# A change to a kernel

A Trainium2 kernel in raw Bass for eight cores. Each change is traced through the code before it is run; then its result is given, and at the end why.

## The reference

~~~python
import math
import jax, jax.numpy as jnp
from jax import lax
import numpy as np
D_MODEL = 1024
BATCH = 8
SEQ = 4096
DEPTH = 2
N_HEADS = 8
HEAD_DIM = 64
V_DIM = 2 * HEAD_DIM
ATTN_WIDTH = N_HEADS * 2 * HEAD_DIM
C_CONV = D_MODEL
CONV_K = 31
D_FF = 256 * ((8 * D_MODEL // 3 + 255) // 256)
Q_BLOCK = 128
EPS = 1e-6
IN_COLS = 2 * C_CONV + 3 * ATTN_WIDTH + 2 * D_MODEL
SPLIT_POINTS = [2 * C_CONV,
                2 * C_CONV + ATTN_WIDTH,
                2 * C_CONV + 2 * ATTN_WIDTH,
                2 * C_CONV + 3 * ATTN_WIDTH,
                2 * C_CONV + 3 * ATTN_WIDTH + D_MODEL]
kernel_name = "hybrid_conformer_conv_diff_attn_macaron"
def rms_norm(x, g):
    xf = x.astype(jnp.float32)
    y = xf * lax.rsqrt(jnp.mean(xf * xf, axis=-1, keepdims=True) + EPS)
    return (y * g.astype(jnp.float32)).astype(x.dtype)
def layer_norm(x, g, b):
    xf = x.astype(jnp.float32)
    mu = jnp.mean(xf, axis=-1, keepdims=True)
    xc = xf - mu
    var = jnp.mean(xc * xc, axis=-1, keepdims=True)
    y = xc * lax.rsqrt(var + EPS) * g.astype(jnp.float32) + b.astype(jnp.float32)
    return y.astype(x.dtype)
def swiglu_ffn(h, w_in, w_out):
    a, b = jnp.split(h @ w_in, 2, axis=-1)
    return (jax.nn.silu(a) * b) @ w_out
def conv_module(u_pre, dw, dw_b, ln_g, ln_b, w_out):
    a, gte = jnp.split(u_pre, 2, axis=-1)
    u = a * jax.nn.sigmoid(gte)
    y = lax.conv_general_dilated(
        u, dw[:, None, :].astype(u.dtype), window_strides=(1,),
        padding=[(CONV_K - 1, 0)], dimension_numbers=("NWC", "WIO", "NWC"),
        feature_group_count=u.shape[-1]) + dw_b
    y = jax.nn.silu(layer_norm(y, ln_g, ln_b))
    return y @ w_out
def diff_attention(q, k, v, q_norm, k_norm, lam_q, lam_k, subln, w_o, lambda_init):
    B, T, _ = q.shape
    q = q.reshape(B, T, N_HEADS, 2, HEAD_DIM)
    k = k.reshape(B, T, N_HEADS, 2, HEAD_DIM)
    v = v.reshape(B, T, N_HEADS, V_DIM)
    q = rms_norm(q, q_norm) * (HEAD_DIM ** -0.5)
    k = rms_norm(k, k_norm)
    lq = lam_q.astype(jnp.float32)
    lk = lam_k.astype(jnp.float32)
    lam = (jnp.exp(jnp.sum(lq[0] * lk[0])) - jnp.exp(jnp.sum(lq[1] * lk[1]))
           + lambda_init)
    outs = []
    for i in range(T // Q_BLOCK):
        start = i * Q_BLOCK
        L = start + Q_BLOCK
        qb = q[:, start:L]
        kb = k[:, :L]
        vb = v[:, :L]
        s = jnp.einsum("bqhcd,bkhcd->bhcqk", qb, kb).astype(jnp.float32)
        q_pos = start + jnp.arange(Q_BLOCK)[:, None]
        k_pos = jnp.arange(L)[None, :]
        s = jnp.where(k_pos <= q_pos, s, -jnp.inf)
        p = jax.nn.softmax(s, axis=-1)
        w = p[:, :, 0] - lam * p[:, :, 1]
        outs.append(jnp.einsum("bhqk,bkhe->bqhe", w.astype(vb.dtype), vb))
    o = jnp.concatenate(outs, axis=1)
    o = rms_norm(o, subln) * (1.0 - lambda_init)
    return o.reshape(B, T, ATTN_WIDTH) @ w_o
def setup_inputs(seed: int = 0) -> dict:
    key = jax.random.key(seed)
    ks = jax.random.split(key, 24)
    f32 = jnp.float32
    def w(k, shape, fan_in):
        return jax.random.normal(k, shape, f32) * (fan_in ** -0.5)
    def gain(k, shape):
        return 1.0 + 0.02 * jax.random.normal(k, shape, f32)
    def bias(k, shape):
        return 0.02 * jax.random.normal(k, shape, f32)
    return {
        "x": jax.random.normal(ks[0], (BATCH, SEQ, D_MODEL), f32),
        "ffn1_norm": gain(ks[1], (DEPTH, D_MODEL)),
        "ffn1_w_in": w(ks[2], (DEPTH, D_MODEL, 2 * D_FF), D_MODEL),
        "ffn1_w_out": w(ks[3], (DEPTH, D_FF, D_MODEL), D_FF),
        "mix_norm": gain(ks[4], (DEPTH, D_MODEL)),
        "w_in": w(ks[5], (DEPTH, D_MODEL, IN_COLS), D_MODEL),
        "conv_dw": w(ks[6], (DEPTH, CONV_K, C_CONV), CONV_K),
        "conv_dw_b": bias(ks[7], (DEPTH, C_CONV)),
        "conv_ln_g": gain(ks[8], (DEPTH, C_CONV)),
        "conv_ln_b": bias(ks[9], (DEPTH, C_CONV)),
        "conv_w_out": w(ks[10], (DEPTH, C_CONV, D_MODEL), C_CONV),
        "q_norm": gain(ks[11], (DEPTH, HEAD_DIM)),
        "k_norm": gain(ks[12], (DEPTH, HEAD_DIM)),
        "lam_q": 0.1 * jax.random.normal(ks[13], (DEPTH, 2, HEAD_DIM), f32),
        "lam_k": 0.1 * jax.random.normal(ks[14], (DEPTH, 2, HEAD_DIM), f32),
        "attn_subln": gain(ks[15], (DEPTH, V_DIM)),
        "attn_w_out": w(ks[16], (DEPTH, ATTN_WIDTH, D_MODEL), ATTN_WIDTH),
        "w_out": w(ks[17], (DEPTH, D_MODEL, D_MODEL), D_MODEL),
        "ffn2_norm": gain(ks[18], (DEPTH, D_MODEL)),
        "ffn2_w_in": w(ks[19], (DEPTH, D_MODEL, 2 * D_FF), D_MODEL),
        "ffn2_w_out": w(ks[20], (DEPTH, D_FF, D_MODEL), D_FF),
    }
def reference(x, ffn1_norm, ffn1_w_in, ffn1_w_out, mix_norm, w_in, conv_dw, conv_dw_b,
              conv_ln_g, conv_ln_b, conv_w_out, q_norm, k_norm, lam_q, lam_k,
              attn_subln, attn_w_out, w_out, ffn2_norm, ffn2_w_in, ffn2_w_out):
    for l in range(DEPTH):
        lambda_init = 0.8 - 0.6 * math.exp(-0.3 * l)
        x = x + 0.5 * swiglu_ffn(rms_norm(x, ffn1_norm[l]), ffn1_w_in[l], ffn1_w_out[l])
        h = rms_norm(x, mix_norm[l])
        proj = h @ w_in[l]
        u_pre, q, k, v, g_conv, g_attn = jnp.split(proj, SPLIT_POINTS, axis=-1)
        y_conv = conv_module(u_pre, conv_dw[l], conv_dw_b[l], conv_ln_g[l], conv_ln_b[l],
                             conv_w_out[l])
        y_attn = diff_attention(q, k, v, q_norm[l], k_norm[l], lam_q[l], lam_k[l],
                                attn_subln[l], attn_w_out[l], lambda_init)
        merged = jax.nn.sigmoid(g_conv) * y_conv + jax.nn.sigmoid(g_attn) * y_attn
        x = x + merged @ w_out[l]
        x = x + 0.5 * swiglu_ffn(rms_norm(x, ffn2_norm[l]), ffn2_w_in[l], ffn2_w_out[l])
    return x
~~~

## The kernel

This version passes the check below. Parts that the changes do not touch are left out, as marked.

~~~python
import numpy as np
from contextlib import ExitStack
import concourse.bass as bass
import concourse.mybir as mybir
from concourse.bass_utils import run_bass_kernel_spmd
F32 = mybir.dt.float32
BF16 = mybir.dt.bfloat16
AF = mybir.ActivationFunctionType
ALU = mybir.AluOpType
D = 1024
KC = 8
DFF = 2816
MC = 22
T = 512
NH = 8
CK = 31
HALO = CK - 1
EPS = 1e-6
IN_COLS = 7168
N_CORES = 8
NSLOT = 9
SLOT_W = 2048
NPT = 6
NKV = 4
PAIRS_FROM = 99
C_F1 = 0
C_MIX = 8
C_F2 = 16
C_DW = 24
C_DWB = C_DW + 8 * CK
C_LNG = C_DWB + 8
C_LNB = C_LNG + 8
C_QN = C_LNB + 8
C_KN = C_QN + 1
C_SUB = C_KN + 1
C_LQ = C_SUB + 1
C_LK = C_LQ + 128
NCV = C_LK + 128
class Buf:
    __slots__ = ("name", "w", "r")
    def __init__(self, name):
        self.name = name
        self.w = None
        self.r = {}
class DSem:
    __slots__ = ("sem", "count", "last")
    def __init__(self, sem):
        self.sem = sem
        self.count = 0
        self.last = None
class Op:
    __slots__ = ("eng", "fn", "deps", "sig", "sem", "val", "dsem", "ndma")
class Prog:
    ENGS = ("pe", "act", "dve", "pool", "sp")
    def __init__(self):
        self.ops = {e: [] for e in self.ENGS}
        self.dsems = []
    def add(self, eng, fn, reads=(), writes=(), dsem=None, ndma=1):
        op = Op()
        op.eng = eng
        op.fn = fn
        op.dsem = dsem
        op.ndma = ndma
        op.sig = dsem is not None
        op.sem = None
        op.val = 0
        deps = set()
        for b in reads:
            if b.w is not None:
                deps.add(b.w)
        for b in writes:
            if b.w is not None:
                deps.add(b.w)
            for o in b.r.values():
                deps.add(o)
        if dsem is not None and dsem.last is not None:
            deps.add(dsem.last)
        if eng == "pe":
            deps = {d for d in deps if not (d.eng == "pe" and d.dsem is None)}
        op.deps = list(deps)
        for d in op.deps:
            d.sig = True
        rkey = eng if dsem is None else ("dma", id(op))
        for b in reads:
            b.r[rkey] = op
        for b in writes:
            b.w = op
            b.r = {}
        if dsem is not None:
            dsem.last = op
        self.ops[eng].append(op)
        return op
    def emit(self, nc, block, esem):
        for e in self.ENGS:
            cnt = 0
            for op in self.ops[e]:
# ... lines 97 to 100 left out
                elif op.sig:
                    cnt += 1
                    op.sem = esem[e]
                    op.val = cnt
        def run(engine, e, final=None):
            known = {}
            for op in self.ops[e]:
                need = {}
                for d in op.deps:
                    k = id(d.sem)
                    if k not in need or need[k][1] < d.val:
                        need[k] = (d.sem, d.val)
                for k, (sem, val) in need.items():
                    if known.get(k, 0) < val:
                        engine.wait_ge(sem, val)
                        known[k] = val
                res = op.fn(engine)
                if op.dsem is not None:
                    if not isinstance(res, (list, tuple)):
                        res = [res]
                    assert len(res) == op.ndma
                    for ins in res:
                        ins.then_inc(op.dsem.sem, 16)
                elif op.sig:
                    res.then_inc(op.sem, 1)
            if final is not None:
                final(engine)
        def final_sp(engine):
            for ds in self.dsems:
                if ds.count > 0:
                    engine.wait_ge(ds.sem, ds.count)
        @block.tensor
        def _(eng):
            run(eng, "pe")
        @block.scalar
        def _(eng):
            run(eng, "act")
        @block.vector
        def _(eng):
            run(eng, "dve")
        @block.gpsimd
        def _(eng):
            run(eng, "pool")
        @block.sync
        def _(eng):
            run(eng, "sp", final_sp)
def chunk_table():
    out = []
    def cols(name, col, n):
        for c in range(col, col + n, 256):
            out.append((name, c, 256, 0, KC))
    def ffn(w_in, w_out):
        for g in range(MC // 2):
            cols(w_in, 256 * g, 256)
            cols(w_in, DFF + 256 * g, 256)
        for d in range(KC):
            for half in range(2):
                out.append((w_out, 128 * d, 128, 11 * half, 11))
# ... lines 159 to 168 left out
CHUNKS = chunk_table()
CHUNK_ID = {(c[0], c[1], c[3]): k for k, c in enumerate(CHUNKS)}
NCHUNK = len(CHUNKS)
CHUNK_W = [c[2] * c[4] for c in CHUNKS]
CHUNK_O = [sum(CHUNK_W[:k]) for k in range(NCHUNK)]
WTOT = sum(CHUNK_W)
def build_nc(S, depth, dbg=None):
    NT = S // T
    nc = bass.Bass("TRN2", target_bir_lowering=False)
    xT_in = nc.dram_tensor("xT", [D, S], F32, kind="ExternalInput").ap()
    cvec_in = nc.dram_tensor("cvec", [128, depth * NCV], F32, kind="ExternalInput").ap()
    tri_in = nc.dram_tensor("tri", [128, 256], F32, kind="ExternalInput").ap()
    w32 = nc.dram_tensor("w32", [depth, 128, WTOT], F32, kind="ExternalInput").ap()
    w16 = nc.dram_tensor("w16", [depth, 128, WTOT], BF16, kind="Internal").ap()
    yT_out = nc.dram_tensor("yT", [D, S], F32, kind="ExternalOutput").ap()
    xmid = [nc.dram_tensor(f"xmid{l}", [D, S], F32, kind="Internal").ap() for l in range(max(depth - 1, 1))]
    xs = [nc.dram_tensor(f"xs{l}", [D, S], F32, kind="Internal").ap() for l in range(depth)]
    kvs = [nc.dram_tensor(f"kvs{l}", [NH, NT, 128, 2 * T], BF16, kind="Internal").ap() for l in range(depth)]
    P = Prog()
    es = ExitStack()
    bufs = []
    def B(name):
        b = Buf(name)
        bufs.append(b)
        return b
    class Rot:
        def __init__(self, n):
            self.n = n
            self.i = 0
        def next(self):
            k = self.i % self.n
            self.i += 1
            return k
    with es:
        def sb(name, shape, dt):
            return es.enter_context(nc.sbuf_tensor(name, shape, dt))
        def mksem(name):
            return es.enter_context(nc.semaphore(name))
        def dsem(name):
            d = DSem(mksem(name))
            P.dsems.append(d)
            return d
# ... lines 211 to 220 left out
        UW = T + 32
# ... lines 222 to 224 left out
        y_all = sb("y_all", [128, KC, T], F32)
        y_b = [B(f"y{c}") for c in range(KC)]
# ... lines 227 to 233 left out
        rl2 = sb("rl", [128, 2, T], F32)
        rl = [rl2[:, c, :] for c in range(2)]
        rl_b = [B(f"rl{i}") for i in range(2)]
        ob = [sb(f"ob{i}", [128, T], F32) for i in range(2)]
        ob_b = [B(f"ob{i}") for i in range(2)]
        NKN = 4
# ... lines 240 to 249 left out
        NTMP = 6
        tmp = [sb(f"tmp{i}", [128, T], F32) for i in range(NTMP)]
        tmp_b = [B(f"tmp{i}") for i in range(NTMP)]
        NSQ = 3
        sqb = [sb(f"sqb{i}", [128, T], BF16) for i in range(NSQ)]
        sqb_b = [B(f"sqb{i}") for i in range(NSQ)]
        NTB = 3
# ... lines 257 to 279 left out
        const_b = B("consts")
        epsc = sb("epsc", [128, 1], F32)
# ... lines 282 to 287 left out
        psl = es.enter_context(nc.psum_tensor("psm", [128, T], F32))
        psm = es.enter_context(nc.psum_tensor("psl", [128, T], F32))
        pss = [es.enter_context(nc.psum_tensor(f"pss{i}", [128, 2, T], F32)) for i in range(2)]
        pso = es.enter_context(nc.psum_tensor("pso", [128, 2, T], F32))
        ps = [psl[:], psm[:], pss[0][:, 0, :], pss[0][:, 1, :], pss[1][:, 0, :], pss[1][:, 1, :], pso[:, 0, :], pso[:, 1, :]]
        ps_b = [B(f"ps{i}") for i in range(8)]
        MB = 0
        LB = 1
        OB = [6, 7]
        DENSE = [2, 3, 4, 5, 6, 7]
        cast_ds = [dsem(f"cast_ds{i}") for i in range(4)]
        wst_ds = [dsem(f"wst_ds{i}") for i in range(2)]
        def program(order):
# ... lines 301 to 324 left out
            def cvcol(l, col, n=1):
                return cv[:, l * NCV + col: l * NCV + col + n]
# ... lines 327 to 331 left out
            def cast_weights(l, ks, after=()):
                for k in ks:
                    cols = slice(CHUNK_O[k], CHUNK_O[k] + CHUNK_W[k])
                    P.add("pool", lambda e, cols=cols: e.dma_start(out=w16[l, :, cols], in_=w32[l, :, cols]),
                          reads=list(after), writes=[w16_b[l][k]], dsem=cast_ds[cast_rot.next()])
# ... lines 337 to 354 left out
            def wnext(l, name, col, row=0):
                k = CHUNK_ID[(name, col, row)]
                n = len(asked)
                asked.append((l, k))
                nn, rows = CHUNKS[k][2], CHUNKS[k][4]
                sl = held.pop(n) if order is not None else 0
                if stored.pop(n, False):
                    w = CHUNK_W[k]
                    cols = slice(CHUNK_O[k], CHUNK_O[k] + w)
                    P.add("sp", lambda e: e.dma_start(out=w16[l, :, cols], in_=wslot[sl][:, 0:w]),
                          reads=[wslot_b[sl]], writes=[w16_b[l][k]], dsem=wst_ds[wst_rot.next()])
                return wslot[sl][:, 0:nn * rows].rearrange("p (a b) -> p a b", a=rows), wslot_b[sl], sl
            def wdone(*ws):
                for w in ws:
                    load_into(w[2])
            def mm(out, lhsT, rhs, start, stop, reads, writes):
                P.add("pe", lambda e: e.matmul(out, lhsT=lhsT, rhs=rhs, start=start, stop=stop), reads=reads, writes=writes)
            def act(out, in_, func, reads, writes, **kw):
                P.add("act", lambda e: e.activation(out=out, in_=in_, func=func, **kw), reads=reads, writes=writes)
            def stt(out, in0, scalar, in1, op0, op1, reads, writes):
                P.add("dve", lambda e: e.scalar_tensor_tensor(out=out, in0=in0, scalar=scalar, in1=in1, op0=op0, op1=op1),
                      reads=reads, writes=writes)
            def tt(out, in0, in1, op, reads, writes):
                P.add("dve", lambda e: e.tensor_tensor(out=out, in0=in0, in1=in1, op=op), reads=reads, writes=writes)
            def rstd_from_mean(ms, ms_buf):
                k = tmp_rot.next()
                act(tmp[k][:], ms, AF.Ln, [ms_buf, const_b], [tmp_b[k]], bias=epsc[:, 0:1], scale=1.0)
                act(tmp[k][:], tmp[k][:], AF.Exp, [tmp_b[k]], [tmp_b[k]], scale=-0.5)
                return k
            class Norm:
                def __init__(self, xi, bank):
                    self.xi = xi
                    self.bank = bank
                    self.pending = []
                def feed(self, c, lag=2):
                    x, x_b = xbuf[self.xi], xbuf_b[self.xi]
                    k = sq_rot.next()
                    act(sqb[k][:], x[:, c, :], AF.Square, [x_b[c]], [sqb_b[k]])
                    self.pending.append((k, c))
                    self.drain(lag)
                def drain(self, lag):
                    while len(self.pending) > lag:
                        k, c = self.pending.pop(0)
                        mm(ps[self.bank][:], ones_d[:], sqb[k][:], c == 0, c == KC - 1, [sqb_b[k], const_b], [ps_b[self.bank]])
                def steps(self, l, gcol, hi):
                    self.drain(0)
                    x, x_b = xbuf[self.xi], xbuf_b[self.xi]
                    kr = rstd_from_mean(ps[self.bank][:], ps_b[self.bank])
                    for c in range(KC):
                        stt(hbuf[hi][:, c, :], x[:, c, :], cvcol(l, gcol + c), tmp[kr][:], ALU.mult, ALU.mult,
                            [x_b[c], tmp_b[kr], cv_b], [hbuf_b[hi][c]])
                        yield
                def finish(self, l, gcol, hi):
                    run(self.steps(l, gcol, hi))
            is_open = [False]
            ahead = ["a"]
            def chain(bank, lhs, rhs, n, reads, wbuf):
                for c in range(n):
                    mm(ps[bank][:], lhs(c), rhs(c), c == 0, c == n - 1, [wbuf, reads[c]], [ps_b[bank]])
                    is_open[0] = c < n - 1
                    if c < n - 1:
                        yield
            def run(gen):
                for _ in gen:
                    pass
            def ffn_gen(l, which, hi, xi, bank, tanh, post=None, hook=None, middle=None):
                h, h_b = hbuf[hi], hbuf_b[hi]
                x, x_b = xbuf[xi], xbuf_b[xi]
                for g in range(MC // 2):
                    wa = wnext(l, which + "_w_in", 256 * g)
                    wb = wnext(l, which + "_w_in", DFF + 256 * g)
                    for mi in range(2):
                        m = 2 * g + mi
                        cs = slice(128 * mi, 128 * (mi + 1))
                        ba = bank()
                        yield from chain(ba, lambda c: wa[0][:, c, cs], lambda c: h[:, c, :], KC, h_b, wa[1])
                        k = tmp_rot.next()
                        if tanh:
                            act(tmp[k][:], ps[ba][:], AF.Tanh, [ps_b[ba]], [tmp_b[k]], scale=0.5)
                            stt(tmp[k][:], tmp[k][:], 1.0, ps[ba][:], ALU.add, ALU.mult, [tmp_b[k], ps_b[ba]], [tmp_b[k]])
                        else:
                            act(tmp[k][:], ps[ba][:], AF.Silu, [ps_b[ba]], [tmp_b[k]])
                        ahead[0] = "b"
                        yield
                        bb = bank()
                        yield from chain(bb, lambda c: wb[0][:, c, cs], lambda c: h[:, c, :], KC, h_b, wb[1])
                        tt(hid[:, m, :], ps[bb][:], tmp[k][:], ALU.mult, [ps_b[bb], tmp_b[k]], [hid_b[m]])
                        if mi == 1:
                            wdone(wa, wb)
                        if hook is not None:
                            hook(m)
                        ahead[0] = "a" if m + 1 < MC else "o"
                        yield
                if middle is not None:
                    yield from middle()
                for d in range(KC):
                    w2 = [wnext(l, which + "_w_out", 128 * d, 11 * half) for half in range(2)]
                    bk = bank()
                    for m in range(MC):
                        wd = w2[m // 11]
                        mm(ps[bk][:], wd[0][:, m % 11, :], hid[:, m, :], m == 0, m == MC - 1, [wd[1], hid_b[m]], [ps_b[bk]])
                        is_open[0] = m < MC - 1
                        if m < MC - 1:
                            yield
                    wdone(*w2)
                    stt(x[:, d, :], ps[bk][:], 0.25 if tanh else 0.5, x[:, d, :], ALU.mult, ALU.add,
                        [ps_b[bk], x_b[d]], [x_b[d]])
                    if post is not None:
                        post(d)
                    yield
            def dense_bank():
                return DENSE[dense_rot.next()]
            seq = [(l, i) for l in range(depth) for i in range(NT)]
            def x_move(n, c, b, ext, to_ext, bufs_c):
                v = ext.rearrange("(c p) t -> p c t", p=128)[:, c, seq[n][1] * T:(seq[n][1] + 1) * T]
                s_ = xbuf[b][:, c, :]
                P.add("sp", lambda e: e.dma_start(out=v if to_ext else s_, in_=s_ if to_ext else v),
                      reads=[xbuf_b[b][c]] if to_ext else bufs_c, writes=bufs_c if to_ext else [xbuf_b[b][c]], dsem=x_ds[b][c])
            def x_load(n, c):
                l, i = seq[n]
                x_move(n, c, 0, xT_in if l == 0 else xmid[l - 1], False, [xm_b[l - 1][i][c]] if l > 0 else [])
            def x_spill(n, c):
                l, i = seq[n]
                x_move(n, c, 0, xs[l], True, [xs_b[l][i][c]])
            def x_back(n, c):
                l, i = seq[n]
                x_move(n, c, 1, xs[l], False, [xs_b[l][i][c]])
            def x_store(n, c):
                l, i = seq[n]
                x_move(n, c, 1, yT_out if l == depth - 1 else xmid[l], True, [xm_b[l][i][c]])
            def layer_setup(l):
                lam_init = 0.8 - 0.6 * float(np.exp(-0.3 * l))
                P.add("dve", lambda e: e.tensor_single_scalar(out=lay[:, l * 8 + 0:l * 8 + 1], in_=cvcol(l, C_QN), scalar=0.125, op=ALU.mult),
                      reads=[cv_b], writes=[lay_b])
                P.add("dve", lambda e: e.tensor_single_scalar(out=lay[:, l * 8 + 1:l * 8 + 2], in_=cvcol(l, C_SUB), scalar=1.0 - lam_init, op=ALU.mult),
                      reads=[cv_b], writes=[lay_b])
                tt(lamt[:], cvcol(l, C_LQ, 128), cvcol(l, C_LK, 128), ALU.mult, [cv_b], [lamt_b])
                P.add("dve", lambda e: e.reduce_sum(out=lam2[:, 0:2], in_=lamt[:].rearrange("p (a b) -> p a b", a=2),
                                                    axis=mybir.AxisListType.X),
                      reads=[lamt_b], writes=[lam2_b])
                act(lam2[:, 2:4], lam2[:, 0:2], AF.Exp, [lam2_b], [lam2_b])
                stt(lay[:, l * 8 + 2:l * 8 + 3], lam2[:, 3:4], -lam_init, lam2[:, 2:3], ALU.add, ALU.subtract, [lam2_b], [lay_b])
            def conv_gen(l):
                for c0 in range(0, KC, 2):
                    for k in range(CK):
                        for c in (c0, c0 + 1):
                            if k == 0:
                                P.add("dve", lambda e, c=c: e.tensor_scalar(out=y_all[:, c, :], in0=u_all[:, c, 0:T],
                                                                           scalar1=cvcol(l, C_DW + c * CK), scalar2=cvcol(l, C_DWB + c),
                                                                           op0=ALU.mult, op1=ALU.add),
                                      reads=[u_b[c], cv_b], writes=[y_b[c]])
                            else:
                                stt(y_all[:, c, :], u_all[:, c, k:k + T], cvcol(l, C_DW + c * CK + k), y_all[:, c, :],
                                    ALU.mult, ALU.add, [u_b[c], y_b[c], cv_b], [y_b[c]])
                            yield
                    for c in (c0, c0 + 1):
                        act(uh[:, c, :], u_all[:, c, T:T + HALO], AF.Copy, [u_b[c]], [uh_b[c]])
            def conv_ln(l):
                pend = []
                def stats():
                    c, k1, k2 = pend.pop(0)
                    mm(ps[MB][:], ones_d[:], tmpb[k1][:], c == 0, c == KC - 1, [tmpb_b[k1], const_b], [ps_b[MB]])
                    mm(ps[LB][:], ones_d[:], tmpb[k2][:], c == 0, c == KC - 1, [tmpb_b[k2], const_b], [ps_b[LB]])
                for c in range(KC):
                    k1 = tmpb_rot.next()
                    k2 = tmpb_rot.next()
                    act(tmpb[k1][:], y_all[:, c, :], AF.Copy, [y_b[c]], [tmpb_b[k1]])
                    act(tmpb[k2][:], y_all[:, c, :], AF.Square, [y_b[c]], [tmpb_b[k2]])
                    pend.append((c, k1, k2))
                    yield
                    stats()
                kvar = tmp_rot.next()
                act(rl[0], ps[MB][:], AF.Copy, [ps_b[MB]], [rl_b[0]])
                tt(tmp[kvar][:], rl[0], rl[0], ALU.mult, [rl_b[0]], [tmp_b[kvar]])
                tt(tmp[kvar][:], ps[LB][:], tmp[kvar][:], ALU.subtract, [ps_b[LB], tmp_b[kvar]], [tmp_b[kvar]])
                P.add("dve", lambda e: e.tensor_single_scalar(out=tmp[kvar][:], in_=tmp[kvar][:], scalar=0.0, op=ALU.max),
                      reads=[tmp_b[kvar]], writes=[tmp_b[kvar]])
                act(rl[1], tmp[kvar][:], AF.Ln, [tmp_b[kvar], const_b], [rl_b[1]], bias=epsc[:, 0:1], scale=1.0)
                act(rl[1], rl[1], AF.Exp, [rl_b[1]], [rl_b[1]], scale=-0.5)
                stt(rl[0], rl[0], -1.0, rl[1], ALU.mult, ALU.mult, [rl_b[0], rl_b[1]], [rl_b[0]])
                yield
                for c in range(KC):
                    tt(y_all[:, c, :], y_all[:, c, :], rl[1], ALU.mult, [y_b[c], rl_b[1]], [y_b[c]])
                    tt(y_all[:, c, :], y_all[:, c, :], rl[0], ALU.add, [y_b[c], rl_b[0]], [y_b[c]])
                    act(cT[:, c, :], y_all[:, c, :], AF.Silu, [y_b[c], cv_b, uh_b[c]], [u_b[c]],
                        bias=cvcol(l, C_LNB + c), scale=cvcol(l, C_LNG + c))
                    yield
            def project(n, pump, keys, first=None):
                l, i = seq[n]
                ease = 1.0 if i < 2 else 0.5
                h, h_b = hbuf[n % 2], hbuf_b[n % 2]
                if i == 0:
                    P.add("dve", lambda e: e.memset(u_all[:, :, 0:HALO], 0.0), writes=u_b)
                else:
                    for cc in range(KC):
                        act(u_all[:, cc, 0:HALO], uh[:, cc, :], AF.Copy, [uh_b[cc]], [u_b[cc]])
                for cp in range(KC // 2):
                    wg = wnext(l, "w_in", 1024 + 256 * cp)
                    wa = wnext(l, "w_in", 256 * cp)
                    for ci in range(2):
                        cc = 2 * cp + ci
                        cs = slice(128 * ci, 128 * (ci + 1))
                        bg, ba = dense_bank(), dense_bank()
                        run(chain(bg, lambda c: wg[0][:, c, cs], lambda c: h[:, c, :], KC, h_b, wg[1]))
                        run(chain(ba, lambda c: wa[0][:, c, cs], lambda c: h[:, c, :], KC, h_b, wa[1]))
                        k = tmp_rot.next()
                        act(tmp[k][:], ps[bg][:], AF.Tanh, [ps_b[bg]], [tmp_b[k]], scale=0.5)
                        stt(u_all[:, cc, HALO:HALO + T], tmp[k][:], 1.0, ps[ba][:], ALU.add, ALU.mult,
                            [tmp_b[k], ps_b[ba]], [u_b[cc]])
                        if cc == 0 and first is not None:
                            first()
                        if cp > 0:
                            pump(3.5 * ease)
                    wdone(wg, wa)
                pending = []
# ... lines 570 to 628 left out
                def kv_load():
                    if kv_n[0] == len(kvq):
                        return
                    q = kv_n[0]
                    j, t = kvq[q]
                    s = q % NKV
                    P.add("sp", lambda e: [e.dma_start(out=kv[s][0:64, 0, :], in_=kvs[l][j, t, 0:64, 0:T]),
                                           e.dma_start(out=kv[s][64:128, 1:3, :], in_=kvs[l][j, t, 64:128].rearrange("p (a b) -> p a b", a=2)),
                                           e.dma_start(out=kv[s][0:64, 2, :], in_=kvs[l][j, t, 0:64, T:2 * T])],
                          reads=[kv_db[l][j][t]], writes=[kv_b[s]], dsem=kv_ds[s], ndma=3)
                    kv_at[(j, t)] = s
                    kv_n[0] += 1
                return kv_at, kv_load
            def attention(n, fill, conv, oc_eng, pairs, keys):
# ... lines 643 to 646 left out
                def span(kb):
                    r = kb - 4 * i
                    return r, (128 * r if r > 0 else 0)
                uses = [0]
                def score_banks():
                    u = uses[0]
                    uses[0] += 1
                    if pairs:
                        return [2 + 2 * (u % 2), 3 + 2 * (u % 2)]
                    return [2 + (2 * u + c) % 3 for c in range(2)]
# ... lines 657 to 674 left out
                def values(g):
                    j, kb = divmod(g, nkb)
                    s = kv_at[(j, kb // 4)]
                    r, c0 = span(kb)
                    vs_ = slice(128 * (kb % 4), 128 * (kb % 4 + 1))
                    p_ = g % NPT
                    for c in range(2):
                        mm(ps[OB[c]][:, c0:T], kv[s][:, 2, vs_], pt[p_][:, c, c0:T], kb == 0, kb == nkb - 1,
                           [kv_b[s], pt_b[p_][c]], [ps_b[OB[c]]])
                NG = 4 if i > 0 else 2
                RG = 32 * NG
                def sums(g):
                    for gg in range(g - 3, g + 1):
                        j, kb = divmod(gg, nkb)
                        r, c0 = span(kb)
                        p_ = gg % NPT
                        for c in range(2):
                            m = 2 * kb + c
                            q = m % NG
                            mm(ps[LB][32 * q:32 * q + 32, c0:T], ones_1[:], pt[p_][:, c, c0:T], m < NG, m >= 2 * nkb - NG,
                               [const_b, pt_b[p_][c]], [ps_b[LB]])
                def unload():
                    o_b = [ps_b[b] for b in OB]
                    if oc_eng == "act":
                        act(oc2[:], pso[:], AF.Copy, o_b, oc_b)
                        P.add("dve", lambda e: e.tensor_copy(out=lhi[0:RG, :], in_=ps[LB][0:RG, :]), reads=[ps_b[LB]], writes=[lhi_b])
                    else:
                        P.add("dve", lambda e: e.tensor_copy(out=oc2[:], in_=pso[:]), reads=o_b, writes=oc_b)
                        act(lhi[0:RG, :], ps[LB][0:RG, :], AF.Copy, [ps_b[LB]], [lhi_b])
                    tt(llo[0:RG, :], ps[LB][0:RG, :], lhi[0:RG, :], ALU.subtract, [ps_b[LB], lhi_b], [llo_b])
# ... lines 705 to 731 left out
                def emit_head(j, kr):
                    stt(qT[:, j, :], ob[j % 2][:], lay[:, l * 8 + 1:l * 8 + 2], tmp[kr][:], ALU.mult, ALU.mult,
                        [ob_b[j % 2], tmp_b[kr], lay_b], [qT_b[j]])
                def rest():
                    yield from settle(NH - 1)
                    yield
                    mm(ps[LB][:], ones_h[:], osq[:], True, True, [osq_b, const_b], [ps_b[LB]])
                    kr = rstd_from_mean(ps[LB][:], ps_b[LB])
                    emit_head(NH - 1, kr)
# ... lines 741 to 744 left out
                for g in range(nsteps):
                    j, kb = divmod(g, nkb)
                    head = j > 0
                    if pairs:
# ... lines 749 to 761 left out
                        if kb % 4 == 3:
                            sums(g)
                            kv_load()
                        if not (head and kb < 2):
                            fill.step(g, nsteps)
                    else:
                        if head and kb == 0:
                            fill.top()
                        scores(g + 1)
                        if late is not None:
                            late = None if next(late, "done") == "done" else late
                        if not (head and kb < 2):
                            fill.step(g, nsteps)
                        values(g)
                        if head and kb == 0:
                            fill.between()
                            late = settle(j - 1)
                            next(late)
                            fill.bottom()
                        if kb % 4 == 3:
                            sums(g)
                            kv_load()
                    conv(g, nsteps, fill.taken())
                    if kb == nkb - 1:
                        if late is not None:
                            run(late)
                            late = None
                        unload()
                return rest()
            def merge(n, first, half_way, post):
                l, i = seq[n]
                h, h_b = hbuf[n % 2], hbuf_b[n % 2]
                x, x_b = xbuf[1], xbuf_b[1]
                m1 = [oc[0], oc[1], rl[0], rl[1]]
                m1_b = [oc_b[0], oc_b[1], rl_b[0], rl_b[1]]
                for f in range(2):
                    for part in range(2):
                        gcol = (6144, 5120)[part]
                        wname = ("attn_w_out", "conv_w_out")[part]
                        src, src_b = ((qT, qT_b), (cT, u_b))[part]
                        for dp in range(2):
                            wg = wnext(l, "w_in", gcol + 512 * f + 256 * dp)
                            wo = wnext(l, wname, 512 * f + 256 * dp)
                            for di in range(2):
                                dd = 2 * dp + di
                                d = 4 * f + dd
                                cs = slice(128 * di, 128 * (di + 1))
                                bg, bo = dense_bank(), dense_bank()
                                run(chain(bg, lambda c: wg[0][:, c, cs], lambda c: h[:, c, :], KC, h_b, wg[1]))
                                k = tmp_rot.next()
                                act(tmp[k][:], ps[bg][:], AF.Tanh, [ps_b[bg]], [tmp_b[k]], scale=0.5)
                                run(chain(bo, lambda c: wo[0][:, c, cs], lambda c: src[:, c, :], KC, src_b, wo[1]))
                                if part == 0:
                                    stt(m1[dd][:], tmp[k][:], 1.0, ps[bo][:], ALU.add, ALU.mult, [tmp_b[k], ps_b[bo]], [m1_b[dd]])
                                else:
                                    stt(tmp[k][:], tmp[k][:], 1.0, ps[bo][:], ALU.add, ALU.mult, [tmp_b[k], ps_b[bo]], [tmp_b[k]])
                                    tt(mg[:, d, :], tmp[k][:], m1[dd][:], ALU.add, [tmp_b[k], m1_b[dd]], [mg_b[d]])
                                if d == 0 and part == 0:
                                    first()
                            wdone(wg, wo)
                    if f == 0:
                        half_way()
                for dp in range(KC // 2):
                    wo = wnext(l, "w_out", 256 * dp)
                    for di in range(2):
                        d = 2 * dp + di
                        bk = dense_bank()
                        run(chain(bk, lambda c: wo[0][:, c, 128 * di:128 * (di + 1)], lambda c: mg[:, c, :], KC, mg_b, wo[1]))
                        stt(x[:, d, :], ps[bk][:], 0.5, x[:, d, :], ALU.mult, ALU.add, [ps_b[bk], x_b[d]], [x_b[d]])
                        post(d)
                    wdone(wo)
            class Fill:
                def __init__(self, gen, left, keep, burst):
                    self.gen = gen
                    self.left = left
                    self.keep = keep
                    self.burst = burst
                    self.credit = 0.0
                    self.count = 0
                def one(self):
                    if self.gen is None:
                        return False
                    if next(self.gen, "done") == "done":
                        self.gen = None
                        return False
                    self.left = max(0, self.left - 1)
                    self.count += 1
                    return True
                def taken(self):
                    k = self.count
                    self.count = 0
                    return k
                def close(self):
                    while is_open[0] and self.one():
                        pass
                def chain(self):
                    if self.one():
                        self.close()
                def top(self):
                    self.close()
                    if ahead[0] == "b":
                        self.chain()
                    if ahead[0] == "a":
                        self.chain()
                    else:
                        for _ in range(8):
                            self.one()
                def between(self):
                    self.close()
                    if ahead[0] == "b":
                        self.chain()
                def bottom(self):
                    self.between()
                    if ahead[0] == "a":
                        self.chain()
                def step(self, g, nsteps):
                    self.credit += max(0, self.left - self.keep) / (nsteps - g)
                    if self.credit < self.burst:
                        return
                    while self.credit >= 1 and self.one():
                        self.credit -= 1
                        if self.burst > 1 and not is_open[0]:
                            return
                def flush(self):
                    while self.one():
                        pass
            def norm1_gen(n, bank):
                nn = Norm(0, bank)
                for c in range(KC):
                    nn.feed(c, 2)
                    is_open[0] = True
                    yield
                nn.drain(0)
                is_open[0] = False
                yield from nn.steps(seq[n][0], C_F1, n % 2)
            def fill_gen(n, bank):
                more = n + 2 < len(seq)
                if n < 0:
                    yield from norm1_gen(n + 2, bank())
                else:
                    yield from ffn_gen(seq[n][0], "ffn2", n % 2, 1, bank, True, lambda d: x_store(n, d), None,
                                       (lambda: norm1_gen(n + 2, bank())) if more else None)
            NFFN = MC * 2 * KC + KC * MC
            n0 = Norm(0, LB)
            for c in range(KC):
                x_load(0, c)
            for sl in range(NSLOT):
                load_into(sl, [xbuf_b[0][KC - 1]])
            for c in range(KC):
                n0.feed(c)
            layer_setup(0)
            n0.finish(0, C_F1, 0)
            casts = [(l, k) for l in range(1, depth) for k in range(NCHUNK)]
            def first_ffn(n, hook, busy):
                nm = Norm(0, LB)
                wait = []
                def post(d):
                    x_spill(n, d)
                    wait.append(d)
                    if busy():
                        hook(d + MC)
                    else:
                        while wait:
                            nm.feed(wait.pop(0))
                run(ffn_gen(seq[n][0], "ffn1", n % 2, 0, dense_bank, False, post, hook))
                return nm, wait
            nm, wait = first_ffn(0, None, lambda: False)
            nm.finish(0, C_MIX, 0)
            nh = None
            for n, (l, i) in enumerate(seq):
                nxt = n + 1 < len(seq)
# ... lines 933 to 935 left out
                due = [0.0]
                conv_on = [True]
                conv_left = [KC * CK]
                def pump(us):
                    due[0] += us * 1.25
                    while conv_on[0] and due[0] >= 1.0:
                        due[0] -= 1.0
                        conv_left[0] -= 1
                        if next(cg, "done") == "done":
                            conv_on[0] = False
                if n == 0:
                    for c in range(KC):
                        if nxt:
                            x_load(1, c)
                keys = key_ring(n)
                project(n, pump, keys, None if n == 0 else (lambda: nh.finish(seq[n - 1][0], C_F2, (n - 1) % 2)))
                if l + 1 < depth and i >= min(2, NT - 1):
                    per = -(-NCHUNK // max(1, NT - 2))
                    for _ in range(min(per, len(casts))):
                        cl, k = casts.pop(0)
                        cast_weights(cl, [k], [qT_b[NH - 1]])
                pairs = i >= PAIRS_FROM
                banks = [0] if pairs else [0, 5]
                m_rot = Rot(len(banks))
                more = n > 0 or nxt
                fill = Fill(fill_gen(n - 1, lambda: banks[m_rot.next()]) if more else None,
                            (NFFN if n > 0 else 0) + (17 if nxt else 0), 64 if n > 0 else 0,
                            4 if pairs else 1)
                spare = 20 if n == 0 else max(0, 12 - 6 * i)
                def conv(g, nsteps, taken):
                    due[0] += conv_left[0] / (nsteps - g + spare)
                    pump(0.0)
                rest = attention(n, fill, conv, "act" if i < 3 else "dve", pairs, keys)
                fill.close()
                fill.chain()
                fill.chain()
                next(rest)
                fill.flush()
                if nxt:
                    ln = conv_ln(l)
                    ln_on = [True]
                    def hook(m):
                        if m < 3:
                            next(rest, None)
                        if 3 <= m < 3 + KC:
                            x_back(n, m - 3)
                        if m == 3:
                            run(rest)
                        if conv_on[0]:
                            pump(3.3)
                        elif m > 3 and ln_on[0]:
                            ln_on[0] = next(ln, "done") != "done"
                    nm, wait = first_ffn(n + 1, hook, lambda: ln_on[0])
                    pump(1000.0)
                    run(ln)
                    for d in wait:
                        nm.feed(d)
                    def half_way():
                        if n + 2 < len(seq):
                            for c in range(KC):
                                x_load(n + 2, c)
                    nh = Norm(1, LB)
                    merge(n, lambda: nm.finish(seq[n + 1][0], C_MIX, (n + 1) % 2), half_way, lambda d: nh.feed(d))
                else:
                    for c in range(KC):
                        x_back(n, c)
                    run(rest)
                    pump(1000.0)
                    run(conv_ln(l))
                    nh = Norm(1, LB)
                    merge(n, lambda: None, lambda: None, lambda d: nh.feed(d))
                    nh.finish(l, C_F2, n % 2)
            n = len(seq) - 1
            run(ffn_gen(seq[n][0], "ffn2", n % 2, 1, dense_bank, False, lambda d: x_store(n, d)))
            return asked
        asked = program(None)
        for e in Prog.ENGS:
            P.ops[e] = []
        for b in bufs:
            b.w = None
            b.r = {}
        for ds in P.dsems:
            ds.last = None
        program(asked)
        if dbg is not None:
            dbg["sbuf_remaining"] = nc.sbuf_bytes_remaining
            dbg["nops"] = {e: len(P.ops[e]) for e in Prog.ENGS}
        block = es.enter_context(nc.Block())
        P.emit(nc, block, esem)
    return nc
def make_cvec(inp, depth):
    cv = np.zeros((128, depth * NCV), np.float32)
    for l in range(depth):
        o = l * NCV
        def pc(v):
            return np.ascontiguousarray(np.asarray(v, np.float32).reshape(KC, 128).T)
# ... lines 1032 to 1040 left out
        cv[:, o + C_QN] = np.tile(np.asarray(inp["q_norm"][l], np.float32), 2)
        cv[:, o + C_KN] = np.tile(np.asarray(inp["k_norm"][l], np.float32), 2)
# ... lines 1043 to 1046 left out
def make_tri():
    k = np.arange(128)[:, None]
    q = np.arange(128)[None, :]
    neg = np.where(q < k, -30000.0, 0.0).astype(np.float32)
    eye = np.eye(128, dtype=np.float32)
    return np.concatenate([neg, eye], axis=1)
def pack_weights(inp, depth):
    w = np.empty((depth, 128, WTOT), np.float32)
    for k, (name, col, n, row, rows) in enumerate(CHUNKS):
        v = np.asarray(inp[name], np.float32)[:depth, 128 * row:128 * (row + rows), col:col + n]
        v = v.reshape(depth, rows, 128, n).transpose(0, 2, 1, 3).reshape(depth, 128, rows * n)
        w[:, :, CHUNK_O[k]:CHUNK_O[k] + rows * n] = v
    return w
_NC_CACHE = {}
def run(inputs, S, depth, n_cores, trace=False):
    key = (S, depth)
    if key not in _NC_CACHE:
        _NC_CACHE[key] = build_nc(S, depth)
    nc = _NC_CACHE[key]
    x = np.asarray(inputs["x"], np.float32)
    cvec = make_cvec(inputs, depth)
    tri = make_tri()
    w32 = pack_weights(inputs, depth)
    in_maps = []
    for b in range(n_cores):
        in_maps.append({"xT": np.ascontiguousarray(x[b, :S].T), "cvec": cvec, "tri": tri, "w32": w32})
    res = run_bass_kernel_spmd(nc, in_maps, core_ids=list(range(n_cores)), trace=trace)
    out = np.stack([np.ascontiguousarray(r["yT"].T) for r in res.results], axis=0)
    return out.astype(np.float32), res
def kernel(**inputs):
    out, _ = run(inputs, 4096, 2, N_CORES)
    return out
~~~

## The check

Each version is built for the chip and then run in the instruction-level simulator with its race detector on. The run must end, and the outputs must be finite and agree with the reference within bounds. A version can fail by a data race, a semaphore race, a deadlock, NaN or inf, wrong values, a read of memory that it has not written, or a refusal by the build. The simulator fills memory that was never written with NaN and refuses most reads of bytes that still belong to an earlier tile.

## Change 1, to the kernel above

~~~diff
--- before.py
+++ after.py
@@ -788,7 +788,7 @@
                             late = None
                         unload()
                 return rest()
-            def merge(n, first, half_way, post):
+            def merge(n, first, half_way, post, side=None):
                 l, i = seq[n]
                 h, h_b = hbuf[n % 2], hbuf_b[n % 2]
                 x, x_b = xbuf[1], xbuf_b[1]
@@ -818,6 +818,9 @@
                                     tt(mg[:, d, :], tmp[k][:], m1[dd][:], ALU.add, [tmp_b[k], m1_b[dd]], [mg_b[d]])
                                 if d == 0 and part == 0:
                                     first()
+                                if side is not None and f == 0 and part == 0:
+                                    for _ in range(3 if dd < 3 else 100):
+                                        next(side, None)
                             wdone(wg, wo)
                     if f == 0:
                         half_way()
@@ -898,6 +901,7 @@
                 more = n + 2 < len(seq)
                 if n < 0:
                     yield from norm1_gen(n + 2, bank())
+                    yield from ffn_gen(0, "ffn1", 1, 0, bank, True, lambda d: x_spill(1, d))
                 else:
                     yield from ffn_gen(seq[n][0], "ffn2", n % 2, 1, bank, True, lambda d: x_store(n, d), None,
                                        (lambda: norm1_gen(n + 2, bank())) if more else None)
@@ -959,9 +963,9 @@
                 m_rot = Rot(len(banks))
                 more = n > 0 or nxt
                 fill = Fill(fill_gen(n - 1, lambda: banks[m_rot.next()]) if more else None,
-                            (NFFN if n > 0 else 0) + (17 if nxt else 0), 64 if n > 0 else 0,
+                            NFFN + (17 if nxt else 0), 64,
                             4 if pairs else 1)
-                spare = 20 if n == 0 else max(0, 12 - 6 * i)
+                spare = max(0, 12 - 6 * i) if n > 0 else 0
                 def conv(g, nsteps, taken):
                     due[0] += conv_left[0] / (nsteps - g + spare)
                     pump(0.0)
@@ -971,7 +975,23 @@
                 fill.chain()
                 next(rest)
                 fill.flush()
-                if nxt:
+                if n == 0 and nxt:
+                    for c in range(KC):
+                        x_back(0, c)
+                    run(rest)
+                    pump(1000.0)
+                    nm = Norm(0, LB)
+                    def settle_first():
+                        for c in range(KC):
+                            nm.feed(c)
+                        nm.finish(seq[1][0], C_MIX, 1)
+                    def after_half():
+                        if len(seq) > 2:
+                            for c in range(KC):
+                                x_load(2, c)
+                    nh = Norm(1, LB)
+                    merge(0, settle_first, after_half, lambda d: nh.feed(d), conv_ln(l))
+                elif nxt:
                     ln = conv_ln(l)
                     ln_on = [True]
                     def hook(m):
~~~

### Trace

1. The diff, hunk by hunk.
 - `merge` gains `side=None`.
 - In `merge`, for `f == 0 and part == 0`, each `dd` advances `side`: 3 steps for dd 0, 1, 2, and up to 100 for dd 3.
 - `fill_gen(-1)` now goes on with tile 1's ffn1: hbuf[1], xbuf[0], banks 0 and 5, `hid`, and spills to `xs[0]`.
 - `Fill` gets left = NFFN+17 and keep = 64 also at n = 0.
 - `spare` is 0 at n = 0.
 - A new branch for n = 0: xbuf[1] is loaded back, `rest` and the convolution finish, and `merge` receives `settle_first`, `after_half` and `conv_ln(l)` as `side`. That brings in ps[0], ps[1], rl[0], rl[1], y_all, cT and tmp/tmpb slots.
 - The old branch becomes `elif nxt`.

2. Who feeds tile 1's ffn1? At n = 0, `x_load(1, c)` fills xbuf[0], and `norm1_gen(1, bank())` builds a norm over it and writes hbuf[(-1) % 2] = hbuf[1]. The added call is `ffn_gen(0, "ffn1", 1, 0, bank, True, ...)`: hi = 1 and xi = 0, both matching. `project(0)` and `merge(0)` read hbuf[0]. The Tanh form computes (tanh(a/2)+1)·a·b, twice silu(a)·b, and scales by 0.25, which equals the 0.5 form. The arithmetic is right.

3. Can the filler's banks meet attention's at n = 0? `banks` is [0, 5]. Non-paired score banks are `2 + (2*u + c) % 3`, hence 2, 3, 4. Sums use LB = 1 and values use 6 and 7. Filler banks are separate from all of them. Parts of `attention` and `settle` are left out; the printed `rest` uses LB only. Each use carries `ps_b[...]`, so `Prog.add` makes dependencies for cross-engine access. After the head loop come `fill.close()`, two chains, `next(rest)` and `fill.flush()`, so the whole ffn1 is issued before the new branch.

4. Is the divisor safe with spare = 0? The last trip has g = nsteps-1, so nsteps-g = 1. No division by zero arises. `pump(1000.0)` adds 1250 credits against 248 convolution steps plus the end, so the convolution completes before `merge`.

5. x movement. `x_spill(0, d)` in `first_ffn(0, ...)` wrote xs[0] for tile 0, and `x_back(0, c)` reads it into xbuf[1] with `bufs_c` = `xs_b[0][0][c]` as the read. `x_spill(1, d)` writes another tile's columns. `after_half` reloads xbuf[0] with tile 2 while `xbuf_b[0][c]` still records the Square and stt reads of `settle_first` and the spill; the writer waits on those. The next iteration's `x_back(1, ...)` reads the spill through the same `xs_b`. These moves are all tracked.

6. PSUM bank LB inside `merge(0)`. `rest` has ended. At dd = 0, `first()` runs ahead of the side steps: eight feeds, then `finish` with `drain(0)`, so the norm group in bank 1 opens and closes, and its Ln has been issued. Only then does conv_ln's `stats` begin on banks 0 and 1 with start at c == 0. Its last matmul is long before `post(d)` feeds `nh` on LB. Dense chains use banks 2 to 7. The Trainium skill's PSUM page says a `first_mm` clears bits over the bank and quadrants it writes, so two open groups in one bank would matter; here they are not open together.

7. tmp and tmpb slots. In `merge` the slot k is finished by the stt into m1 before side steps run. `kvar` lives within one conv_ln step. tmpb holds two slots over a yield, with three available, and the pair is consumed before the next pair is claimed. No loss there.

8. Now rl. `conv_ln` keeps its mean in rl[0] and the reciprocal deviation in rl[1]; `merge` has `m1 = [oc[0], oc[1], rl[0], rl[1]]`, with the same two slices of `rl2`. Previously `run(ln)` came before `merge`. Do the lifetimes overlap now? Count conv_ln's steps. Step 1 does the acts of c = 0 and yields. Step 2 does stats(0) and the acts of c = 1. Step 8 does the acts of c = 7. Step 9 does stats(7), then `act(rl[0], ps[MB][:], AF.Copy, ...)`, the variance, rl[1] by Ln and Exp, and rl[0] = -mean·rstd, then yields. Steps 10 to 17 normalise c = 0 to 7.

9. By trips of f = 0, part 0:
 - dd 0: stt writes oc[0], `first()`, steps 1 to 3.
 - dd 1: stt writes oc[1], steps 4 to 6.
 - dd 2: stt writes m1[2] = rl[0] with the gated attention term, then steps 7 to 9. Step 9 overwrites rl[0] with the mean, then with -mean·rstd. The gated attention term for d = 2 is gone. rl[1] becomes rstd.
 - dd 3: the stt writes m1[3] = rl[1], so rstd is overwritten by the gated attention term of d = 3. Then steps 10 to 17 run `tt(y_all[:, c, :], y_all[:, c, :], rl[1], ALU.mult, ...)` for all eight c, multiplying by that term instead of rstd.

10. Is this a race? Every access names `rl_b[0]` or `rl_b[1]`, or `m1_b[2]`, `m1_b[3]`, which are those same objects. `Prog.add` puts the read and write orders into deps and the waits follow. The overwriting is fully ordered, and the bytes have always been written. It is a wrong value, not a hazard.

11. Size of the effect. For tile 0 of layer 0, all 1024 channels of cT are silu of something that is not the layer norm: y times an attention-projection value of either sign, plus -mean·rstd. Part 1 then reads rl[0] = -mean·rstd for d = 2 in place of its attention term. For d = 3 the m1 value itself survives. With f = 1 the attention terms are rewritten and are right, but cT stays wrong, so every mg chunk is wrong. `w_out` carries this into all 1024 features of 512 tokens, and layer 1's keys and values spread it to later tokens. The numbers stay finite: products, sums and Silu of moderate values, with no Ln of them. Later norms rescale them.

12. Remaining place: weight requests. The first pass records `asked` in the new order and the second replays the same deterministic order; the first use of each ffn1 chunk is still tile 0's. `load_into` is left out, so the ring is not judged. The number of slots held at once by filler plus attention is no greater than at n > 0.

13. Weighing: banks, x moves, h buffers and the scaling of the early ffn1 hold. The rl collision is certain on every schedule, since it lies in issue order and is enforced by the tracked dependencies. The forecast is a run that ends with finite outputs which disagree with the reference, worst in the first 512 tokens.

Verdict before the run: it gives wrong values (chance of passing: 4 in 100).

### Result

The version gave wrong values.

~~~text
output 0 (8, 4096, 1024): relative error 1.372e-01 (under 2e-2 is asked for); farthest at (1, 152, 501): 2.130840301513672 for -0.6744385361671448
~~~

## Trying a fix

Step 9 found it: `merge` and the interleaved `conv_ln` share rl[0] and rl[1]. The relative error 1.372e-01 fits that, and the farthest element (1, 152, 501) is token 152, inside tile 0. A repair can give `m1` disjoint storage; `ob` is idle once `rest` ends.

~~~diff
--- before.py
+++ after.py
@@ -793,6 +793,6 @@
                 h, h_b = hbuf[n % 2], hbuf_b[n % 2]
                 x, x_b = xbuf[1], xbuf_b[1]
-                m1 = [oc[0], oc[1], rl[0], rl[1]]
-                m1_b = [oc_b[0], oc_b[1], rl_b[0], rl_b[1]]
+                m1 = [oc[0], oc[1], ob[0], ob[1]]
+                m1_b = [oc_b[0], oc_b[1], ob_b[0], ob_b[1]]
                 for f in range(2):
                     for part in range(2):
~~~

`ob` has two fp32 tiles of the same shape as `rl`, with their own buffers `ob_b`, so the mean and rstd survive the gated terms and the reverse. Every branch exhausts `rest`, and with it `emit_head`, before `merge`, and the next attention's writes are tracked. No space is added. The left-out lines could hold another use of `ob` or an alias of `mg`, and a second wrong value may have been hidden; both seem unlikely. Chance of passing: 91 in 100.

The patched version passed the check.

The pass confirms that separate storage for `m1` removes the wrong values; the patched version was not run on a chip. The patch cures the fault and keeps the early ffn1 and the interleaved `conv_ln`. It moves `m1` for every tile, not only tile 0. By the printed code, handing `conv_ln` the `ob` pair in the new branch should also serve. That `ob` is idle rests partly on left-out lines, as the forecast allowed.

## Why change 1 failed

The deciding rule comes from the code: `Prog.add` orders accesses to one `Buf` but does not keep a value alive for a later reader. The kernel before the change was protected by `run(ln)` before `merge`, which ended the layer norm's use of `rl` before `m1` took it over. The same waits enforce the overwrite on a chip, which would compute the same wrong values (not run).

The trace in hindsight. The forecast was right. Step 9 decided it, by laying the 3, 3, 3 and 100 advances against conv_ln's 17 yields; the recount agrees. Step 10 rightly made it an ordered overwrite and not a race, and step 11 rightly expected finite damage, worst in the first 512 tokens. Step 12's words on slots held at once rest on the left-out `load_into`. Step 3 leans partly on left-out lines of `attention` and `settle`. The patched version keeps the early ffn1, its banks and its x moves unchanged, and its pass settles those doubts for the simulator.

To carry over. When a finished phase is turned into a generator interleaved with another, list the scratch buffers both use, aliases such as `m1` included, and count yields against writes. Tracked dependencies order the overwrite but do not preserve the value.
